# A change to a kernel

A Trainium2 kernel in raw Bass. Each change is traced through the code before it is run; then its result is given, and at the end why.

## The inputs

From the reference program:

~~~python
D_MODEL = 1024
BATCH = 1
SEQ = 128
DEPTH = 1
DEC_BATCH = 1
DEC_SEQ = 512
PAST_LEN = 128
GRID_W = 64
Q_BLOCK = 128
RMS_EPS = 1e-6
ROPE_THETA = 10000.0
N_MOD = 6
H_A = 8
KV_A = 2
HD_A = 128
H_B = 8
Q_LORA = 256
KV_LORA = 128
NOPE_B = 128
ROPE_B = 64
VD_B = 128
N_EXPERTS = 64
TOP_K = 8
N_GROUPS = 8
TOPK_GROUPS = 4
D_EXPERT = 256
D_SHARED = 256
ROUTED_SCALE = 2.5
EXPERT_BLOCK = 128
IN_SIZES = (H_A * HD_A, KV_A * HD_A, KV_A * HD_A, Q_LORA, KV_LORA, ROPE_B, D_MODEL, D_MODEL)
D_IN = H_A * HD_A + 2 * KV_A * HD_A + Q_LORA + KV_LORA + ROPE_B + 2 * D_MODEL
kernel_name = 'hybrid_gqa_mla_moe_diffusion_step'
~~~

The reference program's inputs, by name, type and shape:

~~~text
x_prompt: float32 [1, 128, 1024]
x_sample: float32 [1, 512, 1024]
c: float32 [1, 1024]
cache_gqa_k: float32 [1, 1, 2, 128, 128]
cache_gqa_v: float32 [1, 1, 2, 128, 128]
cache_mla_ckv: float32 [1, 1, 128, 128]
cache_mla_krope: float32 [1, 1, 128, 64]
c_ctx: float32 [1024]
w_mod: float32 [1, 1024, 6144]
b_mod: float32 [1, 6144]
norm1_g: float32 [1, 1024]
norm2_g: float32 [1, 1024]
w_in: float32 [1, 1024, 4032]
gqa_qn: float32 [1, 128]
gqa_kn: float32 [1, 128]
mla_qa_g: float32 [1, 256]
mla_kva_g: float32 [1, 128]
w_qb: float32 [1, 256, 1536]
w_kvb: float32 [1, 128, 2048]
mla_qn_nope: float32 [1, 128]
mla_qn_rope: float32 [1, 64]
mla_kn_nope: float32 [1, 128]
mla_kn_rope: float32 [1, 64]
w_oa: float32 [1, 1024, 1024]
w_ob: float32 [1, 1024, 1024]
w_out: float32 [1, 1024, 1024]
w_router: float32 [1, 1024, 64]
router_bias: float32 [1, 64]
w_e1: float32 [1, 64, 1024, 256]
w_e3: float32 [1, 64, 1024, 256]
w_e2: float32 [1, 64, 256, 1024]
w_s1: float32 [1, 1024, 256]
w_s3: float32 [1, 1024, 256]
w_s2: float32 [1, 256, 1024]
~~~

## The kernel

This version passes the check below. Parts that the changes do not touch are left out, as marked.

~~~python
from contextlib import ExitStack
import numpy as np
import concourse.bass as bass
from concourse import mybir
F32 = mybir.dt.float32
F32R = mybir.dt.float32r
I32 = mybir.dt.int32
ALU = mybir.AluOpType
ACT = mybir.ActivationFunctionType
AX_X = mybir.AxisListType.X
AX_XY = mybir.AxisListType.XY
P = 128
D = 1024
SEQ, LAT, PAST = 128, 512, 128
TOK = SEQ + LAT
NT = TOK // P
KT = D // P
# ... lines 18 to 21 left out
HA, KVA, HD = 8, 2, 128
HB, QL, KVL, NOPE, ROPE, VD = 8, 256, 128, 128, 64, 128
KEYS = TOK + PAST
NK = KEYS // P
NE, TOPK, NG, TOPG = 64, 8, 8, 4
FE = 256
# ... lines 28 to 31 left out
RING = 4
# ... lines 33 to 42 left out
    def at(self, off, *shape, rows=P):
        n = int(np.prod(shape))
        t, base = (self.tensors[0], 0) if off < self.border else (self.tensors[1], self.border)
        v = t[0:rows, off - base:off - base + n]
        if len(shape) == 2:
            v = v.rearrange("p (a b) -> p a b", a=shape[0])
        if len(shape) == 3:
            v = v.rearrange("p (a b c) -> p a b c", a=shape[0], b=shape[1])
        return v
# ... lines 52 to 55 left out
def build(nc, I, O, S, ctx):
    def sb(name, shape, dt=F32):
        return ctx.enter_context(nc.sbuf_tensor(name, shape, dt))
    def sem(name):
        return ctx.enter_context(nc.semaphore(name))
    M_H, M_OA, M_OB, M_R, M_SC, M_TB = 0, 5120, 10240, 15360, 31744, 40320
    M_END = M_TB + 9728
    mem_at = -(-nc.sbuf_base // 32) * 32
    mem = Mem(sb("mem_h", [P, M_OA]), sb("mem", [P, M_END - M_OA]), M_OA)
# ... lines 65 to 68 left out
    cols = sb("cols", [P, 84])
    modc = sb("modc", [P, 16, 2])
    small = sb("small", [P, 128])
    nhalf = sb("nhalf", [P, 16])
    psum = ctx.enter_context(nc.psum_tensor("psum", [P, 4096], F32))
    def bank(b, n=1):
        return psum[:, b * 512:(b + n) * 512]
# ... lines 76 to 113 left out
    rows = mem.at(M_SC + 5120, 128, rows=84)
# ... lines 115 to 121 left out
    w_mod_v = I["w_mod"][0].rearrange("(k p) n -> p k n", p=P)
# ... lines 123 to 132 left out
    with nc.Block() as block:
        @block.sync
        def _(sp):
            def load_mod(c, half):
                k = half * KT // 2
                sp.dma_start(wmod[c][:, k:k + KT // 2, :], w_mod_v[:, k:k + KT // 2, c * 512:(c + 1) * 512])\
                  .then_inc(s_wm[2 * c + half], 16)
# ... lines 140 to 168 left out
        def _(pool):
            pool.memset(nhalf[:, :], -0.5).then_inc(s_p, 1)
            pool.memset(invlen[:, 0:2], 1.0 / HD).then_inc(s_p, 1)
            pool.memset(invlen[:, 2:3], 1.0 / QL).then_inc(s_p, 1)
            pool.memset(invlen[:, 3:4], 1.0 / KVL).then_inc(s_p, 1)
            pool.memset(invlen[:, 4:5], 1.0 / ROPE).then_inc(s_p, 1)
            pool.wait_ge(s_sqx, NT)
            pool.wait_ge(s_p, 5)
            pool.tensor_scalar(ss, ss, 1.0 / D, EPS, ALU.mult, ALU.add).then_inc(s_p, 1)
            pool.wait_ge(s_p, 6)
            pool.tensor_tensor(rstd, ss, nhalf[:, 0:NT], ALU.pow).then_inc(s_rstd, 1)
# ... lines 180 to 201 left out
        def _(dve):
# ... lines 203 to 220 left out
            for t in range(NT):
                y = min(t, 1)
                dve.wait_ge(s_xT, t + 1)
                for k in range(4):
                    ins = dve.tensor_scalar(hT[:, k, t * P:(t + 1) * P],
# ... lines 226 to 229 left out
        def _(pe):
# ... lines 231 to 234 left out
            for c in range(4):
                for k in range(KT):
                    if k % (KT // 2) == 0:
                        pe.wait_ge(s_wm[2 * c + min(k, 1)], 16)
                    mm = pe.matmul(bank(c)[0:2, :], cols[:, k:k + 9:8], wmod[c][:, k, :],
# ... lines 240 to 302 left out
    CHUNKS = (("q", 0, 512), ("kv", C_KA, 512), ("lat", C_CQ, 448), ("q", 512, 512))
    UNITS = [(c, t) for c in range(4) for t in range(NT)]
    GROUPS = {"q": 4, "kv": 2, "lat": 3}
    AHEAD = {1: (0, 3), 2: (3, 6), 3: (6, KT)}
    def project_mla(pe, h, t):
# ... lines 308 to 311 left out
        for k in range(2):
            mm = pe.matmul(pZ[:, 640 + t * ROPE:640 + (t + 1) * ROPE], cqT[:, k, t * P:(t + 1) * P],
# ... lines 314 to 321 left out
    with nc.Block() as block:
# ... lines 323 to 346 left out
        def _(pe):
            def project(i):
# ... lines 349 to 357 left out
                for k in range(KT):
                    if i == 0:
                        pe.wait_ge(s_wlP if k % 2 else s_wlV, k // 2 + 1)
                    xh, xl = hHi[:, k, t * P:(t + 1) * P], hLo[:, k, t * P:(t + 1) * P]
                    pe.matmul(out, xh, zHi[b][:, k, 0:w], start=(k == 0), stop=False)
                    pe.matmul(out, xl, zHi[b][:, k, 0:w], start=False, stop=False)
                    mm = pe.matmul(out, xh, zLo[b][:, k, 0:w], start=False, stop=(k == KT - 1))
                mm.then_inc(s_z, 1)
            def turn(i):
# ... lines 367 to 371 left out
                kind = CHUNKS[UNITS[i][0]][0]
# ... lines 373 to 391 left out
        def _(act):
# ... lines 393 to 399 left out
            def squares(i):
                c, t = UNITS[i]
                kind = CHUNKS[c][0]
# ... lines 403 to 415 left out
            def untangle(i):
                c, t = UNITS[i]
                kind = CHUNKS[c][0]
                act.wait_ge(s_zT, i + 1)
                ps = bank(4 + i % 2)
                if kind == "q":
                    h = 4 * (c // 3)
                    ins = act.activation(qT[:, h:h + 4, t * P:(t + 1) * P], ps.rearrange("p (h t) -> p h t", h=4),
                                         ACT.Copy)
                elif kind == "kv":
                    ins = take_keys(ps, key_col(t))
                else:
# ... lines 428 to 430 left out
                    ins = take_latent(ps, key_col(t))
# ... lines 432 to 454 left out
        def _(pool):
            def weights_lo(c, ks):
                w, b = CHUNKS[c][2], c % 2
                for k in ks:
                    pool.wait_ge(s_wh, KT * c + k + 1)
                    pool.tensor_tensor(zLo[b][:, k, 0:w], wz[b][:, k, 0:w], zHi[b][:, k, 0:w].bitcast(F32),
                                       ALU.subtract).then_inc(s_wlP, 1)
            weights_lo(0, range(1, KT, 2))
            for i, (c, t) in enumerate(UNITS):
                g = GROUPS[CHUNKS[c][0]]
                pool.wait_ge(s_zm, i + 1)
                pool.tensor_tensor(zrs[i % 2][:, 0:g], zss[i % 2][:, 0:g], nhalf[:, 0:g], ALU.pow).then_inc(s_zr, 1)
                if t in AHEAD and c < 3:
                    weights_lo(c + 1, range(*AHEAD[t]))
        @block.vector
        def _(dve):
# ... lines 471 to 482 left out
            def sums(i):
                c, t = UNITS[i]
                kind, g, ss, q = CHUNKS[c][0], GROUPS[CHUNKS[c][0]], zss[i % 2], zq[i % 2]
                dve.wait_ge(s_zq, i + 1)
                if kind == "lat":
                    for j, (a, w) in enumerate(((0, QL), (256, KVL), (384, ROPE))):
                        ins = dve.tensor_reduce(ss[:, j:j + 1], q[:, a:a + w], AX_X, ALU.add)
# ... lines 490 to 495 left out
            def apply(i):
                c, t = UNITS[i]
                kind, g, rs = CHUNKS[c][0], GROUPS[CHUNKS[c][0]], zrs[i % 2]
# ... lines 499 to 521 left out
                for a, b in ((0, h), (h, 0)):
                    ins = dve.tensor_tensor(r3[:, :, a:a + h], n3[:, :, b:b + h],
# ... lines 524 to 526 left out
            def lows(ps, col, keys, rope):
                if keys:
                    ins = dve.tensor_tensor(kLoA[:, :, col:col + P], ps[:, 0:256].rearrange("p (g t) -> p g t", g=KVA),
                                            kHiA[:, :, col:col + P].bitcast(F32), ALU.subtract)
                if rope:
                    ins = dve.tensor_tensor(krLo[:, col:col + P], ps[0:ROPE, 3 * P:4 * P],
# ... lines 533 to 550 left out
            for i in range(n):
# ... lines 552 to 556 left out
                if i == 2:
                    tables(CqB, CkB, CqB, gB, ROPE, SCALE_B)
                    tables(SqB, SkB, SqB, gB, ROPE, SCALE_B)
                    dve.sem_inc(s_gd, 1)
# ... lines 561 to 565 left out
    hz = mem.at(M_TB, 960)
    hq = mem.at(M_TB + 960, 1280)
    hr = mem.at(M_TB + 2240, 320)
    nmax = small[:, 48:53]
    rsum = small[:, 56:61]
    rinv = small[:, 64:69]
# ... lines 572 to 581 stand in the diff
            mem.at(M_TB + 4096, 2048).rearrange("p (q k n) -> p q k n", q=2, k=KT)]
    w_oa_v = I["w_oa"][0].rearrange("(k p) n -> p k n", p=P)
    w_ob_v = I["w_ob"][0].rearrange("(k p) n -> p k n", p=P)
    s_mwf = sem("s_mwf")
    def attend(kind, oT, q_of, k_of, v_of, at):
        mla = kind == "b"
        pr = [mem.at(at[b], 640) for b in range(2)]
        pT = mem.at(at[2], 5, LAT)
# ... lines 590 to 596 stand in the diff
        N = len(TILES)
        SB = 1 if mla else 2
        rT = [bank(7), pZ[:, 640:768]]
        def score_tile(n):
            b = 1 if mla else n % 2
            if TILES[n][1] == 0:
                return psum[:, 1024 * b:1024 * b + P]
            return psum[:, 1024 * b:1024 * (b + 1)].rearrange("p (a c) -> p a c", a=2)[:, :, 0:320]
# ... lines 605 to 610 left out
        with nc.Block() as block:
            if mla:
                @block.sync
                def _(sp):
# ... lines 615 to 636 stand in the diff
                    mm = project_mla(pe, h, t)
                    if t == NT - 1:
                        mm.then_inc(s["Z"], 1)
                def turn_q(h):
# ... lines 641 to 644 left out
                    if h:
                        pe.wait_ge(s["Ce"], h)
# ... lines 647 to 649 left out
                def scores(n):
                    h, t = TILES[n]
                    if t == 0 and mla:
                        pe.wait_ge(s["qe"], 3 * h + 3)
                        pe.wait_ge(s["ql"], 3 * h + 3)
                        pe.wait_ge(s["kl"], h + 1)
                    elif t == 0:
                        pe.wait_ge(s["ql"], h + 1)
# ... lines 658 to 662 left out
                    for a, (c, w) in enumerate([(0, P)] if t == 0 else [(P, 320), (P + 320, 320)]):
# ... lines 664 to 666 left out
                        mm = pe.matmul(o, qh[:, tok], kl[:, key], start=False, stop=not mla)
                        if mla:
                            pe.matmul(o, qs[:, tok], krHH[:, key], start=False, stop=False)
                            mm = pe.matmul(o, qs[0:ROPE, tok], krLo[:, key], start=False, stop=True)
                    mm.then_inc(s["S"], 1)
# ... lines 672 to 681 left out
                def values(n):
                    h, t = TILES[n]
                    v = v_of(h)
                    pe.wait_ge(s["TeV"], n + 1)
# ... lines 686 to 693 stand in the diff
                    if t == 1 and h:
                        pe.wait_ge(s["Oe"], h)
                    for j, kt in enumerate(KEY_TILES):
                        mm = pe.matmul(pO[:, (t - 1) * P:t * P], v[:, kt, :], pT[:, j, (t - 1) * P:t * P],
# ... lines 698 to 710 stand in the diff
                for n in range(N + 2):
                    if n < N:
                        h, t = TILES[n]
                        if mla and h + 1 < nh and t == NT - 1:
                            turn_q(h + 1)
                        scores(n)
                        if mla and h + 1 < nh and t == 0:
                            for p in range(NT):
                                project(h + 1, p)
                    if 1 <= n <= N:
# ... lines 721 to 728 stand in the diff
                    act.wait_ge(s["Z"], h + 1)
                    act.activation(hz[:, 0:960], pZ[:, 0:960], ACT.Square).then_inc(s["sq"], 1)
                def take_q(h):
                    act.wait_ge(s["QT"], h + 1)
                    qh, ql, qs = q_of(h)
                    act.activation(qh, pZ[:, 0:TOK], ACT.Copy, scale=qk_gain).then_inc(s["qe"], 1)
                    act.activation(qs[:, 4 * P:TOK], rT[1], ACT.Copy).then_inc(s["qe"], 1)
                    act.wait_ge(s["QR"], h + 1)
                    act.activation(qs[:, 0:4 * P], rT[0], ACT.Copy).then_inc(s["qe"], 1)
# ... lines 738 to 744 left out
                def take_p(n):
                    t = TILES[n][1]
                    act.wait_ge(s["T"], n + 1)
                    act.activation(pT[:, 4, (t - 1) * P:t * P], pT_ps[:, 512:640], ACT.Copy).then_inc(s["TeA"], 1)
# ... lines 749 to 772 left out
                def _(pool):
                    def keys(h):
                        kh, kl = k_of(h)
                        if h >= 2:
                            pool.wait_ge(s["S"], NT * (h - 1))
                        pool.tensor_copy(kh, kB[:, h, :]).then_inc(s["kh"], 1)
                        pool.wait_ge(s["kh"], h + 1)
                        pool.tensor_tensor(kl, kB[:, h, :], kh.bitcast(F32), ALU.subtract).then_inc(s["kl"], 1)
                    keys(0)
                    for h in range(nh):
                        pool.wait_ge(s["ms"], h + 1)
                        pool.tensor_tensor(hrs, hss, nhalf[:, 0:2 * NT], ALU.pow).then_inc(s["rs"], 1)
                        if h + 1 < nh:
                            keys(h + 1)
            else:
                @block.gpsimd
                def _(pool):
                    for h in range(nh):
                        qh, ql, _ = q_of(h)
                        if h >= 2:
                            pool.wait_ge(s["S"], NT * (h - 1))
                        pool.tensor_copy(qh, qT[:, h, :]).then_inc(s["qh"], 1)
                        pool.wait_ge(s["qh"], h + 1)
                        pool.tensor_tensor(ql, qT[:, h, :], qh.bitcast(F32), ALU.subtract).then_inc(s["ql"], 1)
            @block.vector
            def _(dve):
# ... lines 799 to 830 left out
                def remainder(h):
                    qh, ql, qs = q_of(h)
                    low = slice(ROPE, P)
                    dve.wait_ge(s["qe"], 3 * h + 2)
                    dve.scalar_tensor_tensor(out=ql, in0=pZ[:, 0:TOK], scalar=qk_gain, in1=qh.bitcast(F32),
                                             op0=ALU.mult, op1=ALU.subtract).then_inc(s["ql"], 1)
                    dve.tensor_tensor(qs[low, 4 * P:TOK], rT[1][low, :], qs[low, 4 * P:TOK].bitcast(F32), ALU.subtract)\
                       .then_inc(s["ql"], 1)
                    dve.wait_ge(s["qe"], 3 * h + 3)
                    dve.tensor_tensor(qs[low, 0:4 * P], rT[0][low, :], qs[low, 0:4 * P].bitcast(F32), ALU.subtract)\
                       .then_inc(s["ql"], 1)
                def maximum(n):
                    t = TILES[n][1]
                    dve.wait_ge(s["S"], n + 1)
# ... lines 845 to 854 left out
                def take_p(n):
                    t = TILES[n][1]
                    dve.wait_ge(s["T"], n + 1)
                    if t == 0:
                        dve.tensor_copy(pTc, pT_ps[:, 0:P]).then_inc(s["TeV"], 1)
# ... lines 860 to 876 stand in the diff
                    if n >= 1:
                        take_p(n - 1)
                    if n < N:
                        normalise(n)
                        h, t = TILES[n]
                        if mla and h + 1 < nh:
# ... lines 883 to 885 left out
                                scale(h + 1)
                            if t == 2:
# ... lines 888 to 901 stand in the diff
    qLoA = fp32r("qa_lo", M_OA, HA, TOK)
    attend("a", oA, lambda h: (qHiA[h % 2][:, :], qLoA[:, h, :], None),
           lambda h: (kHiA[:, h // (HA // KVA), :], kLoA[:, h // (HA // KVA), :]),
           lambda h: vA[:, :, h // (HA // KVA), :], (M_R + 8448, M_R + 9088, M_R))
    kB = mem.at(M_R, HB, KEYS)
    vB = mem.at(M_R + 6144, NK, HB, VD)
    kz = [mem.at(M_SC + 2048 + KEYS * b, KEYS) for b in range(2)]
    kn = [mem.at(M_SC + 2048 + KEYS * (2 + b), KEYS) for b in range(2)]
    kss = [small[:, 100 + 6 * b:106 + 6 * b] for b in range(2)]
    krs = [small[:, 112 + 6 * b:118 + 6 * b] for b in range(2)]
    names = ("kv", "sq", "ss", "ms", "rs", "kn", "v", "T", "e")
    sk = {n: nc.alloc_semaphore(name=f"s_k_{n}") for n in names}
    KV = NOPE + VD
    pKV = [psum[:, 1536 * b:1536 * (b + 1)].rearrange("p (k c) -> p k c", c=KV) for b in range(2)]
    pKT = psum[:, 3072:3072 + KEYS]
    with nc.Block() as block:
        @block.sync
        def _(sp):
            sp.dma_start(wqb, I["w_qb"][0].rearrange("(k p) n -> p k n", p=P)).then_inc(s_wqb, 16)
        @block.tensor
        def _(pe):
            pe.wait_ge(s_wkvb, 16)
            def expand(h, b, first=False):
                if not first:
                    pe.wait_ge(sk["v"], h)
                for kt in range(NK):
                    mm = pe.matmul(pKV[b][:, kt, :], ckvT[:, kt * P:(kt + 1) * P], wkvb[:, bass.ds(h * KV, KV)],
# ... lines 929 to 949 left out
        def _(act):
            def squares(h, b):
                act.wait_ge(sk["kv"], h + 1)
                act.activation(kz[b].rearrange("p (k d) -> p k d", k=NK), pKV[b][:, :, 0:NOPE], ACT.Square)\
                   .then_inc(sk["sq"], 1)
            def take_v(h, b):
                act.wait_ge(sk["kn"], h + 1)
                act.activation(vB[:, :, bass.ds(h, 1), :].rearrange("p k a d -> p k (a d)"), pKV[b][:, :, NOPE:KV],
                               ACT.Copy).then_inc(sk["v"], 1)
            act.sem_inc(sk["v"], 1)
            squares(0, 0)
            with act.Fori(0, HB // 2 - 1) as i:
                for b in range(2):
                    squares(2 * i + b + 1, 1 - b)
                    take_v(2 * i + b, b)
            squares(HB - 1, 1)
            take_v(HB - 2, 0)
            take_v(HB - 1, 1)
        @block.gpsimd
        def _(pool):
            with pool.Fori(0, HB // 2) as i:
                for b in range(2):
                    pool.wait_ge(sk["ms"], 2 * i + b + 1)
                    pool.tensor_tensor(krs[b], kss[b], nhalf[:, 0:NK], ALU.pow).then_inc(sk["rs"], 1)
# ... lines 974 to 1002 left out
    for b, o in enumerate((wkvb_at, mem_at + 4 * (M_SC + 1024))):
        qB.append([nc.alloc_sbuf_tensor_at(f"qb_{n}{b}", [P, TOK], F32R, offset=o + 4 * TOK * j)[:, :]
                   for j, n in enumerate(("hi", "lo", "rope"))])
    kHiB = [fp32r(f"kb_hi{b}", o, KEYS) for b, o in enumerate((M_TB + 8960, M_SC + 2944))]
    kLoB = fp32r("kb_lo", M_R, HB, KEYS)
    attend("b", oB, lambda h: qB[h % 2], lambda h: (kHiB[h % 2][:, :], kLoB[:, h, :]), lambda h: vB[:, :, h, :],
           (M_TB + 3200, M_SC + 3712, M_SC + 4352))
    HALF = TOK // 2
    def wparts(name, byte):
        return nc.alloc_sbuf_tensor_at(name, [P, 2, KT, P], F32R, offset=byte)
    oAHi, oALo = parts("oa_hi", mem_at + 4 * M_R), parts("oa_lo", mem_at + 4 * M_OA)
    oBHi, oBLo = parts("ob_hi", mem_at + 4 * M_OA), parts("ob_lo", mem_at + 4 * M_OB)
# ... lines 1015 to 1028 stand in the diff
            for phase in range(2):
                do(phase, 8 * phase, 0, 0)
                do(phase, 8 * phase + 1, 1, 1)
                with eng.Fori(1, KT // 2) as i:
                    for b in range(2):
# ... lines 1034 to 1055 stand in the diff
                        cols_ = slice(f * HALF, (f + 1) * HALF)
                        out = bank(4 * b + 2 * q + f)[:, 0:HALF]
                        for k in range(KT):
                            if isinstance(c, int) and j == 0 and f == 0 and q == 1:
                                pe.wait_ge(sg["xl"], 8 * phase + k + 1)
                            pe.matmul(out, whi[b][:, q, k, :], hi[:, k, cols_], start=(k == 0), stop=False)
                            pe.matmul(out, whi[b][:, q, k, :], lo[:, k, cols_], start=False, stop=False)
                            mm = pe.matmul(out, wlo[b][:, q, k, :], hi[:, k, cols_], start=False,
# ... lines 1064 to 1069 stand in the diff
                if isinstance(c, int) and c == 0:
                    act.wait_ge(s_mwf, 32)
# ... lines 1072 to 1075 left out
                for q in range(2):
                    act.activation(whi[b][:, q, :, :], wraw[b][:, q], ACT.Copy).then_inc(sg["wh"], 1)
# ... lines 1078 to 1083 stand in the diff
                    rows_hi(oAHi, oA)
                if isinstance(c, int) and c == 8:
                    act.wait_ge(sg["mm"], 8)
                    rows_hi(oBHi, oB)
                if not last:
# ... lines 1089 to 1098 stand in the diff
                with act.Fori(1, KT // 2 - phase) as i:
                    for b in range(2):
# ... lines 1101 to 1106 stand in the diff
                for q in range(2):
                    pool.wait_ge(sg["wh"], 2 * c + q + 1)
                    pool.tensor_tensor(wlo[b][:, q, :, :], wraw[b][:, q], whi[b][:, q, :, :].bitcast(F32),
                                       ALU.subtract).then_inc(sg["wl"], 1)
            over_chunks(pool, weights_lo)
        @block.vector
        def _(dve):
            def rows_lo(n, hi, lo, raw):
# ... lines 1115 to 1125 stand in the diff
                    m = mT[:, bass.ds(j, 1), f * HALF:(f + 1) * HALF].rearrange("p a t -> p (a t)")
                    y = bank(4 * b + 2 + f)[:, 0:HALF]
                    if phase == 0:
                        dve.tensor_tensor(m, sig[f], y, ALU.mult).then_inc(sg["m"], 1)
                    else:
                        dve.tensor_tensor(part[f], sig[f], y, ALU.mult).then_inc(sg["x"], 1)
                if phase == 1:
                    dve.wait_ge(sg["x"], 2 * c - 14)
# ... lines 1134 to 1139 stand in the diff
    modb = mem.at(M_OA, 8, D)
    h2T = hT
    x1 = mem.at(M_TB, NT, D)
    xres = [mem.at(M_TB + 5120 + 1024 * b, D) for b in range(2)]
    h2 = mem.at(M_TB + 7168, D)
    h2p = mem.at(M_TB + 8192, D)
    wr = mem.at(M_OB + 3072, KT, NE)
    rbias = mem.at(M_SC + 8392, NE)
    sc = mem.at(M_OB + 3584, NT, NE)
    RS1, RS2 = small[:, 0:1], small[:, 1:2]
    sel = mem.at(M_OB + 3904, NT, NE)
    wn = mem.at(M_OB + 4224, NT, NE)
    rsc = mem.at(M_OB + 4544, 576)
# ... lines 1153 to 1157 left out
    enum, gtri, pnum = cst[:, 256:320], cst[:, 320:384], cst[:, 384:385]
    triX, triI = cst[0:NE, 385:449], cst[0:NE, 449:513]
# ... lines 1160 to 1167 stand in the diff
    s_tin = sem("s_tin")
    s_tz = sem("s_tz")
# ... lines 1170 to 1172 left out
    s_modb = sem("s_modb")
# ... lines 1174 to 1178 left out
    sr = {n: sem(f"s_r_{n}") for n in names}
    sh = {n: sem(f"s_sh_{n}") for n in ("h", "si", "g", "T", "te", "y", "ye")}
    def shared_up(pe, t, out):
        for k in range(KT):
            mm = pe.matmul(out.rearrange("p (a n) -> p a n", a=2), h2T[:, k, t * P:(t + 1) * P],
# ... lines 1184 to 1188 left out
    def select(dve, t):
# ... lines 1190 to 1192 left out
        for g in range(NG):
            ins = dve.max(gm8[:, g, :], bia[:, g * 8:g * 8 + 8])
# ... lines 1195 to 1213 left out
        dve.sem_inc(s_sel, 1)
# ... lines 1215 to 1217 left out
        chain(dve.tensor_scalar(wn[:, t, :], wn[:, t, :], wsum, ROUTED_SCALE, ALU.mult, ALU.mult))
        select_chain[0] = chain.n
# ... lines 1220 to 1229 stand in the diff
            sp.dma_start(cst[:, :], I["route_consts"]).then_inc(s_cst, 16)
            for a, n in enumerate(("w_s1", "w_s3")):
                sp.dma_start(w13[SH][:, a], I[n][0].rearrange("(k p) n -> p k n", p=P)).then_inc(s_shw, 16)
            sp.dma_start(w2[SH], I["w_s2"][0].rearrange("(f p) n -> p f n", p=P)).then_inc(s_shw, 16)
# ... lines 1234 to 1236 left out
            sp.dma_start(S["slots"].rearrange("(p n) w -> p n w", n=NBLK), tabs[:, 0:NBLK, :]).then_inc(s_tin, 16)
            for t in range(NT):
                if t >= 1 and t + 1 < NT:
                    sp.wait_ge(sr["x"], 2 * t)
                    sp.dma_start(xres[(t + 1) % 2], I["x_sample"][0, t * P:(t + 1) * P, :])\
                      .then_inc(s_xr[(t + 1) % 2], 16)
                sp.wait_ge(sr["hp"], t + 1)
# ... lines 1244 to 1258 stand in the diff
                if t >= 1:
                    pe.wait_ge(sr["teV"], t)
                    pe.wait_ge(sr["teA"], t)
                for k in range(KT):
                    tr = pe.transpose(bank(4, 2)[:, k * P:(k + 1) * P], h2[:, k * P:(k + 1) * P], ident[:, :])
                tr.then_inc(sr["T"], 1)
            def router(t):
                if t == 0:
                    pe.wait_ge(s_wr, 16)
                pe.wait_ge(sr["teV"], t + 1)
                pe.wait_ge(sr["teA"], t + 1)
                if t >= 1:
                    pe.wait_ge(sr["sc"], t)
                for k in range(KT):
                    mm = pe.matmul(bank(6)[:, t * NE:(t + 1) * NE], h2T[:, k, t * P:(t + 1) * P], wr[:, k, :],
                                   start=(k == 0), stop=(k == KT - 1))
                mm.then_inc(sr["lg"], 1)
# ... lines 1276 to 1285 left out
        def _(act):
            for t in range(NT):
                act.wait_ge(sr["x"], 2 * t + 2)
                if t >= 1:
                    act.wait_ge(sr["hp"], t)
                    act.wait_ge(s_hp, 16 * t)
                act.activation(h2p, x1[:, t, :], ACT.Square, accum_out=RS1).then_inc(sr["sq"], 1)
                act.wait_ge(sr["h"], 2 * t + 2)
                act.activation(h2p.rearrange("q (k p) -> q k p", k=KT), h2.rearrange("q (p k) -> q k p", k=KT),
                               ACT.Copy).then_inc(sr["hp"], 1)
                act.wait_ge(sr["T"], t + 1)
                act.activation(h2T[:, 4:8, t * P:(t + 1) * P], bank(5).rearrange("p (k t) -> p k t", k=4), ACT.Copy)\
                   .then_inc(sr["teA"], 1)
                act.wait_ge(sr["lg"], t + 1)
                act.activation(sc[:, t, :], bank(6)[:, t * NE:(t + 1) * NE], ACT.Sigmoid).then_inc(sr["sc"], 1)
        @block.gpsimd
        def _(pool):
            for t in range(NT):
                pool.wait_ge(sr["sq"], t + 1)
                pool.tensor_scalar(RS1, RS1, 1.0 / D, EPS, ALU.mult, ALU.add).then_inc(sr["ms"], 1)
                pool.wait_ge(sr["ms"], t + 1)
# ... lines 1307 to 1313 stand in the diff
                y = min(t, 1)
                dve.wait_ge(sr["a"], t + 1)
                dve.wait_ge(s_xr[t % 2], 16 * (t // 2 + 1))
                dve.tensor_tensor(x1[:, t, :], bank(2 * (t % 2), 2), modb[:, 2 + y, :], ALU.mult)\
# ... lines 1318 to 1323 stand in the diff
                    dve.wait_ge(sr["hp"], t)
                dve.scalar_tensor_tensor(out=h2, in0=x1[:, t, :], scalar=RS2, in1=modb[:, 4 + y, :],
                                         op0=ALU.mult, op1=ALU.mult).then_inc(sr["h"], 1)
                dve.wait_ge(sr["h"], 2 * t + 1)
                dve.tensor_tensor(h2, h2, modb[:, 6 + y, :], ALU.add).then_inc(sr["h"], 1)
                if 1 <= t < NT - 1:
                    select(dve, t - 1)
                dve.wait_ge(sr["T"], t + 1)
                dve.tensor_copy(h2T[:, 0:4, t * P:(t + 1) * P], bank(4).rearrange("p (k t) -> p k t", k=4))\
                   .then_inc(sr["teV"], 1)
# ... lines 1334 to 1367 left out
    s_w13 = [sem(f"s_w13_{u}") for u in range(RING)]
    s_w2 = [sem(f"s_w2_{u}") for u in range(RING)]
    w13_src = [I[n][0].rearrange("e (p k) n -> p e k n", k=KT) for n in ("w_e1", "w_e3")]
    w2_src = I["w_e2"][0].rearrange("e (p f) n -> p e f n", p=P)
    def load_w13(sp, n, u):
        for a in range(2):
            sp.dma_start(w13[u][:, a], w13_src[a][:, bass.ds(n, 1)].rearrange("p e k n -> p (e k) n"))\
              .then_inc(s_w13[u], 16)
    def load_w2(sp, n, u):
        sp.dma_start(w2[u], w2_src[:, bass.ds(n, 1)].rearrange("p e f n -> p (e f) n")).then_inc(s_w2[u], 16)
    xg = [mem.at(B0 + 768 + 1024 * b, D) for b in range(2)]
    yb = [mem.at(M_H + 4096, D), mem.at(B0 + 2816, D)]
# ... lines 1380 to 1386 stand in the diff
    gi = [sb(f"gi{b}", [P, 1], I32) for b in range(2)]
    si = [sb(f"si{b}", [P, 1], I32) for b in range(2)]
    names = ("gi", "si", "Tx", "xh", "xl", "h13", "l13", "u", "sl", "g", "Th", "te", "y", "ye", "z")
# ... lines 1390 to 1394 left out
    pX, pH, pG, pY = psum[:, 0:1024], bank(2), bank(3), psum[:, 2048:3072]
# ... lines 1396 to 1398 left out
    with nc.Block() as block:
        @block.sync
        def _(sp):
            for u in range(SH):
                load_w13(sp, u, u)
                load_w2(sp, u, u)
            sp.wait_ge(s_zero, 1)
            for t in range(NT):
                sp.dma_start(S["sums1"][t * P:(t + 1) * P, :], xg[1]).then_inc(s_acc0, 16)
            for t in range(NT - 1):
                sp.wait_ge(sh["ye"], t + 1)
                sp.dma_start(S["sums"][t * P:(t + 1) * P, :], ysh[:, t, :]).then_inc(s_acc, 16)
            sp.wait_ge(s_tsc, 16 * NT * TOPK)
            sp.dma_start(tabs[:, 0:NBLK, :], S["slots"].rearrange("(r a n) w -> a r n w", a=16, n=NBLK))\
              .then_inc(s_tab, 16)
            sp.wait_ge(sh["ye"], NT)
            sp.dma_start(S["sums"][(NT - 1) * P:NT * P, :], ysh[:, NT - 1, :]).then_inc(s_acc, 16)
        @block.tensor
        def _(pe):
# ... lines 1418 to 1422 left out
            def down(t):
# ... lines 1424 to 1426 left out
                for c in range(2):
                    for f in range(2):
                        mm = pe.matmul(bank(2 + c), gT[:, f, :], w2[SH][:, f, c * 512:(c + 1) * 512],
# ... lines 1430 to 1445 left out
            mm = place(NT - 1, NT - 1)
# ... lines 1447 to 1461 left out
        def _(act):
            def silu(t):
                act.wait_ge(sh["h"], t + 1)
                act.activation(hs, up_bank(t)[:, 0:FE], ACT.Silu).then_inc(sh["si"], 1)
            silu(0)
            for t in range(NT):
                act.wait_ge(sh["T"], t + 1)
                act.activation(gT.rearrange("p f t -> p (f t)"), bank(1)[:, 0:256], ACT.Copy).then_inc(sh["te"], 1)
                if t + 1 < NT:
                    act.wait_ge(sh["g"], t + 1)
                    silu(t + 1)
                act.wait_ge(sh["y"], t + 1)
                act.activation(ysh[:, t, :], bank(2, 2), ACT.Copy).then_inc(sh["ye"], 1)
# ... lines 1475 to 1554 left out
    with nc.Block() as block:
# ... lines 1556 to 1636 left out
        def _(pe):
# ... lines 1638 to 1641 left out
            def step(n, i, u, guard):
# ... lines 1643 to 1647 left out
                def down():
# ... lines 1649 to 1653 left out
                    for c in range(2):
                        cs = slice(c * 512, (c + 1) * 512)
                        for f in range(2):
                            mm = pe.matmul(pY[:, cs], gT[:, f, :], w2[v][:, f, cs], start=(f == 0), stop=(f == 1))
# ... lines 1658 to 1663 left out
                def up():
                    pe.wait_ge(se["xl"], 2 * n + 2)
                    pe.wait_ge(se["l13"], 2 * n + 2)
                    for k in range(KT):
                        mm = thrice(pH.rearrange("p (a n) -> p a n", a=2), xHi[:, k, :], xLo[:, k, :],
# ... lines 1669 to 1758 left out
        def _(sp):
            for t in range(NT):
                sp.dma_start(yt[:, t, :], sums[0][t * P:(t + 1) * P, :]).then_inc(s_yt[t], 16)
                sp.dma_start(yt1[:, t, :], sums[1][t * P:(t + 1) * P, :]).then_inc(s_yt[t], 16)
        @block.scalar
        def _(act):
            for t in range(NT):
                act.wait_ge(s_cc, t + 1)
                dst = O["yp"][0] if t == 0 else O["ys"][0, (t - 1) * P:t * P, :]
                act.dma_start(dst, yt[:, t, :]).then_inc(s_fin, 16)
            act.wait_ge(s_fin, 16 * NT)
        @block.vector
        def _(dve):
            for t in range(NT):
                r = yt[:, t, :]
                dve.wait_ge(s_yt[t], 32)
                dve.tensor_tensor(r, r, yt1[:, t, :], ALU.add).then_inc(s_cb, 1)
                dve.wait_ge(s_cb, 2 * t + 1)
                dve.tensor_tensor(r, r, g2b[:, min(t, 1), :], ALU.mult).then_inc(s_cb, 1)
                dve.wait_ge(s_cb, 2 * t + 2)
                dve.tensor_tensor(r, r, x1[:, t, :], ALU.add).then_inc(s_cc, 1)
# ... lines 1780 to 1818 left out
def kernel(**inputs):
# ... lines 1820 to 1822 left out
    arrays, ins = {}, {}
    for name, a in [(n, inputs[n]) for n in _INS] + list(constants().items()):
        a = np.ascontiguousarray(a)
        arrays[f"in_{name}"] = a
# ... lines 1827 to 1833 stand in the diff
        "sums1": nc.dram_tensor("sums1", [TOK, D], F32, kind="Internal").ap(),
    }
    program(nc, ins, outs, scratch)
    r = run_bass_kernel_spmd(nc, [arrays], core_ids=[0])
    return tuple(r.results[0][f"out_{n}"] for n, _ in _OUTS)
~~~

## The check

Each version is built for the chip and then run in the instruction-level simulator with its race detector on. The run must end, and the outputs must be finite and agree with the reference within bounds. A version can fail by a data race, a semaphore race, a deadlock, NaN or inf, wrong values, a read of memory that it has not written, or a refusal by the build. The simulator fills memory that was never written with NaN and refuses most reads of bytes that still belong to an earlier tile.

## Change 1, to the kernel above

~~~diff
--- before.py
+++ after.py
@@ -572,10 +572,6 @@
     hss = small[:, 72:82]
     hrs = small[:, 88:98]
     MODS = 4
-    wmh = mem.at(M_R + 3072, KT, 512)
-    modrow = mem.at(M_OB, MODS * D, rows=2)
-    gainrow = mem.at(M_OB + MODS * D, D, rows=2)
-    pM = bank(7)[0:2, :]
     s_mrow = sem("s_mrow")
     KEY_TILES = [1, 2, 3, 4, 5]
     wraw = [wkvb.rearrange("p (q k n) -> p q k n", q=2, k=KT),
@@ -590,7 +586,7 @@
         pTc = mem.at(at[2] + 2560, P)
         names = ("S", "nm", "exp", "ri", "pn", "T", "TeV", "TeA", "O", "Oe", "C", "Ce") + (
             ("Z", "sq", "ss", "ms", "rs", "qn", "rot", "q", "QT", "QR", "qe", "ql", "kh", "kl") if mla else
-            ("qh", "ql", "wmA", "wmB", "br", "Ma", "Mb", "Me", "mr"))
+            ("qh", "ql"))
         s = {n: nc.alloc_semaphore(name=f"s_{kind}_{n}") for n in names}
         nh = HA
         TILES = [(h, t) for h in range(nh) for t in range(NT)]
@@ -615,22 +611,6 @@
                     sp.wait_ge(s["S"], NT * (nh - 1))
                     for q, w, c in ((0, w_in_v, C_GA), (1, w_oa_v, 0)):
                         sp.dma_start(wraw[0][:, q], w[:, :, c:c + P]).then_inc(s_mwf, 16)
-            else:
-                @block.sync
-                def _(sp):
-                    sp.dma_start(modrow, I["b_mod"][:, 2 * D:6 * D].to_broadcast([2, MODS * D])).then_inc(s["br"], 16)
-                    sp.dma_start(gainrow, I["norm2_g"].to_broadcast([2, D])).then_inc(s["br"], 16)
-                    for h in range(nh):
-                        c = 2 * D + 512 * h
-                        for half, (done, got) in enumerate((("Ma", "wmA"), ("Mb", "wmB"))):
-                            k = 4 * half
-                            if h:
-                                sp.wait_ge(s[done], h)
-                            sp.dma_start(wmh[:, k:k + 4, :], w_mod_v[:, k:k + 4, c:c + 512]).then_inc(s[got], 16)
-                    sp.wait_ge(s["mr"], 1)
-                    sp.dma_start(S["mod_rows"].rearrange("(v y) d -> y v d", y=2),
-                                 modrow.rearrange("y (v d) -> y v d", v=MODS)).then_inc(s_mrow, 16)
-                    sp.wait_ge(s_mrow, 16)
             @block.tensor
             def _(pe):
                 def project(h, t):
@@ -686,8 +666,6 @@
                     if t == 0:
                         if h:
                             pe.wait_ge(s["Ce"], h)
-                            if not mla:
-                                pe.wait_ge(s["Me"], h)
                         pe.matmul(pC, v[:, 0, :], pTc, start=True, stop=True).then_inc(s["C"], 1)
                         return
                     pe.wait_ge(s["TeA"], late(n))
@@ -698,13 +676,6 @@
                                        start=(j == 0), stop=(j == 4))
                     if t == NT - 1:
                         mm.then_inc(s["O"], 1)
-                def modulation(h, part):
-                    pe.wait_ge(s["wmA" if part == 0 else "wmB"], 16 * (h + 1))
-                    if part == 0:
-                        pe.wait_ge(s["Ce"], h + 1)
-                    for k in range(4 * part, 4 * part + 4):
-                        mm = pe.matmul(pM, cols[:, k:k + 9:8], wmh[:, k, :], start=(k == 0), stop=(k == KT - 1))
-                    mm.then_inc(s["Ma" if part == 0 else "Mb"], 1)
                 if mla:
                     pe.sem_inc(s["Z"], 1)
                     turn_q(0)
@@ -721,8 +692,6 @@
                         turn_p(n - 1)
                     if n >= 2:
                         values(n - 2)
-                    if n < N and t >= 3 and not mla:
-                        modulation(h, t - 3)
             @block.scalar
             def _(act):
                 def squares(h):
@@ -860,17 +829,11 @@
                     else:
                         dve.tensor_copy(pT[:, 0:4, (t - 1) * P:t * P],
                                         pT_ps[:, 0:512].rearrange("p (j q) -> p j q", j=4)).then_inc(s["TeV"], 1)
-                def take_mod(h):
-                    dve.wait_ge(s["Mb"], h + 1)
-                    row = modrow[:, h * 512:(h + 1) * 512]
-                    dve.tensor_tensor(row, row, pM, ALU.add).then_inc(s["Me"], 1)
                 if mla:
                     sums(0)
                     scale(0)
                     rotate(0)
                     remainder(0)
-                else:
-                    dve.wait_ge(s["br"], 32)
                 for n in range(N + 1):
                     if n < N:
                         maximum(n)
@@ -888,14 +851,6 @@
                                 rotate(h + 1)
                             if t == 3:
                                 remainder(h + 1)
-                        if not mla and t == 0 and h:
-                            take_mod(h - 1)
-                if not mla:
-                    take_mod(nh - 1)
-                    dve.wait_ge(s["Me"], nh)
-                    row = modrow[:, 2 * D:3 * D]
-                    dve.scalar_tensor_tensor(out=row, in0=row, scalar=1.0, in1=gainrow, op0=ALU.add, op1=ALU.mult)\
-                       .then_inc(s["mr"], 1)
         nc.clear_and_free_semaphores(list(s.values()))
         nc.all_engine_barrier()
     qHiA = [fp32r(f"qa_hi{b}", M_R + 7168 + 640 * b, TOK) for b in range(2)]
@@ -1015,14 +970,20 @@
     mT = mem.at(M_R + 6144, KT, TOK)
     whi = [wparts(f"w_hi{b}", mem_at + 4 * (M_TB + 2048 * b)) for b in range(2)]
     wlo = [wparts("w_lo0", wkvb_at), wparts("w_lo1", mem_at + 4 * (M_TB + 4096))]
-    wout = mem.at(M_SC + 1024, KT - 1, D)
-    wout7 = mem.at(M_R + 11264, 1, D)
+    wout = [mem.at(M_R + D * k, D) for k in range(6)] + [mem.at(M_SC + 6144, D), mem.at(M_R + 11264, D)]
+    MC = MODS * D // 16
+    wmh = [mem.at(M_SC + 2048 + 2048 * b, KT, MC) for b in range(2)]
+    macc = [[mem.at(M_TB + 7424 + 2 * MC * b + MC * y, MC) for y in range(2)] for b in range(2)]
+    brow = [mem.at(M_TB + 8448 + MC * b, MC) for b in range(2)]
+    mrow = [mem.at(M_TB + 8960 + MC * b, MC, rows=2) for b in range(2)]
+    pick = small[:, 124:127]
+    s_wmh = [sem(f"s_wmh{b}") for b in range(2)]
     w_out_v = I["w_out"][0].rearrange("(k p) n -> p k n", p=P)
     sig = [mem.at(M_TB + 6144 + HALF * f, HALF) for f in range(2)]
     part = [mem.at(M_TB + 6784 + HALF * f, HALF) for f in range(2)]
     s_mw = [sem(f"s_mw{b}") for b in range(2)]
     s_wout = sem("s_wout")
-    names = ("wh", "wl", "xh", "xl", "g", "mm", "sig", "x", "m")
+    names = ("wh", "wl", "xh", "xl", "g", "mm", "sig", "x", "m", "set", "mac", "ma", "mo")
     sg = {n: nc.alloc_semaphore(name=f"s_g_{n}") for n in names}
     with nc.Block() as block:
         def over_chunks(eng, do):
@@ -1034,22 +995,40 @@
                         do(phase, 2 * i + 8 * phase + b, 2 * i + b, b)
         @block.sync
         def _(sp):
+            def load_mod(c, b):
+                if not (isinstance(c, int) and c < 2):
+                    sp.wait_ge(sg["ma"], c - 1)
+                sp.dma_start(wmh[b], w_mod_v[:, :, bass.ds(c * MC + 2 * D, MC)]).then_inc(s_wmh[b], 16)
+                sp.dma_start(brow[b][0:1, :], I["b_mod"][:, bass.ds(c * MC + 2 * D, MC)]).then_inc(s_wmh[b], 16)
             def load(phase, c, j, b):
                 if isinstance(c, int) and c == 0:
+                    sp.wait_ge(sg["set"], 5)
+                    load_mod(0, 0)
                     return
                 if not (isinstance(c, int) and c == 1):
                     sp.wait_ge(sg["mm"], c - 1)
                 for q, (w, o) in enumerate((((w_in_v, C_GA), (w_oa_v, 0)), ((w_in_v, C_GB), (w_ob_v, 0)))[phase]):
                     sp.dma_start(wraw[b][:, q], w[:, :, bass.ds(j * P + o, P)]).then_inc(s_mw[b], 16)
-                if isinstance(c, int) and c == 1:
-                    sp.dma_start(wout, w_out_v[:, 0:KT - 1, :]).then_inc(s_wout, 16)
-                    sp.dma_start(wout7, w_out_v[:, KT - 1:KT, :]).then_inc(s_wout, 16)
+                load_mod(c, b)
+                if isinstance(c, int) and c == 9:
+                    for k in range(KT):
+                        sp.dma_start(wout[k], w_out_v[:, k, :]).then_inc(s_wout, 16)
             over_chunks(sp, load)
         @block.tensor
         def _(pe):
+            def gather_mod(c, b):
+                pe.wait_ge(sg["ma"], c)
+                for f in range(2):
+                    out = bank(4 * b + f)[0:2, HALF:HALF + MC // 2]
+                    for y in range(2):
+                        mm = pe.matmul(out, pick[:, 1 - y:3 - y], macc[1 - b][y][:, f * MC // 2:(f + 1) * MC // 2],
+                                       start=(y == 0), stop=(y == 1))
+                return mm
             def chunk(phase, c, j, b):
                 if not (isinstance(c, int) and c < 2):
                     pe.wait_ge(sg["m"], 2 * c - 2)
+                if not (isinstance(c, int) and c == 0):
+                    gather_mod(c, b)
                 for q, (hi, lo) in enumerate((((hHi, hLo), (oAHi, oALo)), ((hHi, hLo), (oBHi, oBLo)))[phase]):
                     pe.wait_ge(sg["wl"], 2 * c + q + 1)
                     for f in range(2):
@@ -1064,6 +1043,8 @@
                                            stop=(k == KT - 1))
                     mm.then_inc(sg["g" if q == 0 else "mm"], 1)
             over_chunks(pe, chunk)
+            pe.wait_ge(sg["m"], 30)
+            gather_mod(16, 0).then_inc(sg["g"], 1)
         @block.scalar
         def _(act):
             def weights_hi(c, b):
@@ -1078,6 +1059,15 @@
             def rows_hi(hi, raw):
                 for k in range(KT):
                     act.activation(hi[:, k, :], raw[:, k, :], ACT.Copy).then_inc(sg["xh"], 1)
+            def take_mod(c, b):
+                if not (isinstance(c, int) and c < 3):
+                    act.wait_ge(s_mrow, 16 * c - 32)
+                act.activation(mrow[1 - b].rearrange("p (a n) -> p a n", a=2),
+                               psum[0:2, 2048 * b:2048 * b + 1024].rearrange("p (a n) -> p a n", a=2)
+                               [:, :, HALF:HALF + MC // 2], ACT.Copy).then_inc(sg["mo"], 1)
+            def store_mod(c, b):
+                act.wait_ge(sg["mo"], c)
+                act.dma_start(S["mod_rows"][:, bass.ds(c * MC - MC, MC)], mrow[1 - b]).then_inc(s_mrow, 16)
             def do(phase, c, j, b, last=False):
                 if isinstance(c, int) and c == 0:
                     weights_hi(0, 0)
@@ -1089,10 +1079,13 @@
                     weights_hi(c + 1, 1 - b)
                 act.wait_ge(sg["g"], c + 1)
                 if not (isinstance(c, int) and c == 0):
+                    take_mod(c, b)
                     act.wait_ge(sg["m"], 2 * c)
                 for f in range(2):
                     ins = act.activation(sig[f], bank(4 * b + f)[:, 0:HALF], ACT.Sigmoid)
                 ins.then_inc(sg["sig"], 1)
+                if not (isinstance(c, int) and c == 0):
+                    store_mod(c, b)
             for phase in range(2):
                 do(phase, 8 * phase, 0, 0)
                 do(phase, 8 * phase + 1, 1, 1)
@@ -1101,6 +1094,9 @@
                         do(phase, 2 * i + 8 * phase + b, 2 * i + b, b)
             do(1, 14, 6, 0)
             do(1, 15, 7, 1, last=True)
+            act.wait_ge(sg["g"], 17)
+            take_mod(16, 0)
+            store_mod(16, 0)
         @block.gpsimd
         def _(pool):
             def weights_lo(phase, c, j, b):
@@ -1115,11 +1111,25 @@
                 for k in range(KT):
                     dve.wait_ge(sg["xh"], 8 * n + k + 1)
                     dve.tensor_tensor(lo[:, k, :], raw[:, k, :], hi[:, k, :].bitcast(F32), ALU.subtract).then_inc(sg["xl"], 1)
+            def accumulate(c, b):
+                dve.wait_ge(s_wmh[b], 16 * c + 32 - 16 * b)
+                for k in range(KT):
+                    for y in range(2):
+                        if k:
+                            dve.wait_ge(sg["mac"], 16 * c + 2 * k + y - 1)
+                        ins = dve.scalar_tensor_tensor(out=macc[b][y], in0=wmh[b][:, k, :],
+                                                       scalar=cols[:, k + 8 * y:k + 8 * y + 1],
+                                                       in1=brow[b] if k == 0 else macc[b][y],
+                                                       op0=ALU.mult, op1=ALU.add)
+                        ins.then_inc(sg["mac"], 1)
+                dve.wait_ge(sg["mac"], 16 * c + 16)
+                dve.sem_inc(sg["ma"], 1)
             def combine(phase, c, j, b):
                 if isinstance(c, int) and c == 0:
                     rows_lo(0, oAHi, oALo, oA)
                 if isinstance(c, int) and c == 8:
                     rows_lo(1, oBHi, oBLo, oB)
+                accumulate(c, b)
                 dve.wait_ge(sg["sig"], c + 1)
                 dve.wait_ge(sg["mm"], c + 1)
                 for f in range(2):
@@ -1134,6 +1144,10 @@
                     for f in range(2):
                         m = mT[:, bass.ds(j, 1), f * HALF:(f + 1) * HALF].rearrange("p a t -> p (a t)")
                         dve.tensor_tensor(m, m, part[f], ALU.add).then_inc(sg["m"], 1)
+            for b in range(2):
+                dve.memset(brow[b], 0.0).then_inc(sg["set"], 1)
+            for v in range(3):
+                dve.memset(pick[:, v:v + 1], float(v == 1)).then_inc(sg["set"], 1)
             over_chunks(dve, combine)
     nc.clear_and_free_semaphores(list(sk.values()) + list(sg.values()))
     nc.all_engine_barrier()
@@ -1160,8 +1174,10 @@
     recs = mem.at(M_SC + 8192, NT * TOPK, 4).bitcast(I32)
     kidx = mem.at(M_SC + 8352, NT * TOPK).bitcast(I32)
     tabs = mem.at(M_TB + 9288, NBLK + RING + 1, 4).bitcast(I32)
-    w13 = [mem.at(M_R + 6144 * ((u + 1) % RING), 2, KT, FE) for u in range(RING)]
-    w2 = [mem.at(M_R + 6144 * ((u + 1) % RING) + 4096, 2, D) for u in range(RING)]
+    SLOT = (1, 0, 3, 2)
+    w13 = [mem.at(M_R + 6144 * SLOT[u], 2, KT, FE) for u in range(RING)]
+    w2 = [mem.at(M_R + 6144 * SLOT[u] + 4096, 2, D) for u in range(RING)]
+    gainb = mem.at(M_SC + 2048, D)
     SH = RING - 1
     s_cst = sem("s_cst")
     s_rec = sem("s_rec")
@@ -1220,10 +1236,12 @@
     with nc.Block() as block:
         @block.sync
         def _(sp):
-            sp.wait_ge(s_mrow, 16)
+            sp.wait_ge(s_mrow, 16 * 16)
             sp.dma_start(xres[0], I["x_prompt"][0]).then_inc(s_xr[0], 16)
             for r, a in enumerate((2, 3, 6, 7, 4, 5, 0, 1)):
-                sp.dma_start(modb[:, a, :], S["mod_rows"][r:r + 1, :].to_broadcast([P, D])).then_inc(s_modb, 16)
+                row = S["mod_rows"][r % 2:r % 2 + 1, r // 2 * D:(r // 2 + 1) * D]
+                sp.dma_start(modb[:, a, :], row.to_broadcast([P, D])).then_inc(s_modb, 16)
+            sp.dma_start(gainb, I["norm2_g"].to_broadcast([P, D])).then_inc(s_modb, 16)
             sp.dma_start(xres[1], I["x_sample"][0, 0:P, :]).then_inc(s_xr[1], 16)
             sp.dma_start(wr, I["w_router"][0].rearrange("(k p) n -> p k n", p=P)).then_inc(s_wr, 16)
             sp.dma_start(rbias, I["router_bias"].to_broadcast([P, NE])).then_inc(s_rb, 16)
@@ -1244,15 +1262,14 @@
                 sp.dma_start(S["h2"][t * P:(t + 1) * P, :], h2p).then_inc(s_hp, 16)
         @block.tensor
         def _(pe):
-            pe.wait_ge(s_wout, 32)
+            pe.wait_ge(s_wout, 16 * KT)
             def out_proj(t):
                 if t >= 2:
                     pe.wait_ge(sr["x"], 2 * (t - 2) + 2)
                 for c in range(2):
                     for k in range(KT):
                         mm = pe.matmul(bank(2 * (t % 2) + c), mT[:, k, t * P:(t + 1) * P],
-                                       (wout[:, k, c * 512:(c + 1) * 512] if k < KT - 1 else
-                                        wout7[:, 0, c * 512:(c + 1) * 512]), start=(k == 0), stop=(k == KT - 1))
+                                       wout[k][:, c * 512:(c + 1) * 512], start=(k == 0), stop=(k == KT - 1))
                 mm.then_inc(sr["a"], 1)
             def turn(t):
                 pe.wait_ge(sr["h"], 2 * (t + 1))
@@ -1307,7 +1324,7 @@
                 pool.tensor_tensor(RS2, RS1, nhalf[:, 0:1], ALU.pow).then_inc(sr["rs"], 1)
         @block.vector
         def _(dve):
-            dve.wait_ge(s_modb, 16 * 8)
+            dve.wait_ge(s_modb, 16 * 9)
             dve.wait_ge(s_rb, 16)
             dve.wait_ge(s_cst, 16)
             for t in range(NT):
@@ -1318,6 +1335,11 @@
                    .then_inc(sr["x"], 1)
                 dve.wait_ge(sr["x"], 2 * t + 1)
                 dve.tensor_tensor(x1[:, t, :], x1[:, t, :], xres[t % 2], ALU.add).then_inc(sr["x"], 1)
+                if t == 0:
+                    for a in (4, 5):
+                        dve.scalar_tensor_tensor(out=modb[:, a, :], in0=modb[:, a, :], scalar=1.0, in1=gainb,
+                                                 op0=ALU.add, op1=ALU.mult).then_inc(sr["c"], 1)
+                    dve.wait_ge(sr["c"], 2)
                 dve.wait_ge(sr["rs"], t + 1)
                 if t >= 1:
                     dve.wait_ge(sr["T"], t)
@@ -1380,7 +1402,7 @@
     def halves(name, byte, *shape):
         return nc.alloc_sbuf_tensor_at(name, [P, *shape], F32R, offset=byte)
     wHi13 = [halves(f"e_whi13_{b}", mem_at + 4 * o, 2, KT, FE) for b, o in enumerate((M_H, M_OA + 2048))]
-    ring_at = [mem_at + 4 * (M_R + 6144 * ((u + 1) % RING)) for u in range(RING)]
+    ring_at = [mem_at + 4 * (M_R + 6144 * SLOT[u]) for u in range(RING)]
     wLo13 = [halves(f"e_wlo13_{u}", ring_at[u], 2, KT, FE) for u in range(RING)]
     xHi, xLo = halves("e_xhi", wkvb_at, KT, P), halves("e_xlo", wkvb_at + 4 * 1024, KT, P)
     held = sb("held", [1, 2])
@@ -1827,7 +1849,7 @@
         ins[name] = nc.dram_tensor(f"in_{name}", a.shape, mybir.dt.from_np(a.dtype), kind="ExternalInput").ap()
     outs = {n: nc.dram_tensor(f"out_{n}", s, F32, kind="ExternalOutput").ap() for n, s in _OUTS}
     scratch = {
-        "mod_rows": nc.dram_tensor("mod_rows", [8, D], F32, kind="Internal").ap(),
+        "mod_rows": nc.dram_tensor("mod_rows", [2, 4 * D], F32, kind="Internal").ap(),
         "h2": nc.dram_tensor("h2", [TOK, D], F32, kind="Internal").ap(),
         "slots": nc.dram_tensor("slots", [P * NBLK, 4], I32, kind="Internal").ap(),
         "sums": nc.dram_tensor("sums", [TOK, D], F32, kind="Internal").ap(),
~~~

### Trace

1. Hunks in order.
 - Attend "a" loses `wmh`, `modrow`, `gainrow`, `pM`, the semaphores wmA, wmB, br, Ma, Mb, Me, mr, its sync program, `modulation` and `take_mod`.
 - Gate block: `wout` becomes eight rows at M_R+1024k (k<6), M_SC+6144 and M_R+11264. New are `wmh`, `macc`, `brow`, `mrow`, `pick`, `s_wmh[2]` and sg set/mac/ma/mo. There are new programs on sync, PE, ACT and DVE.
 - Router: `SLOT`, `gainb`, `s_mrow` wait 256, nine `s_modb` loads, the (1+x)*gain product on DVE through `sr["c"]`.
 - Expert ring: `ring_at` follows `SLOT`. `mod_rows` becomes [2, 4096].

2. Removed waits. "Me" protected `pM` in bank 7 and `br` protected `modrow`; both users go with them. PE's remaining `pe.wait_ge(s["Ce"], h)` still guards `pC`. The sync program of attend "a" disappears whole. Nothing else in the printed lines waits on the removed names.

3. Space in the gate block. MC = 4*1024/16 = 256. `macc` is M_TB+7424..8448, `brow` 8448..8960, `mrow` 8960..9472, below 9728. `part` ends at 6784+640 = 7424. `wmh` is M_SC+2048..6144 and `wout[6]` starts at 6144. `pick` is small 124:127; `krs` ends at 124. No overlap there.

4. Does `wout` 0..4 overwrite `oAHi` (M_R..M_R+5120) too early? It loads at `c == 9`, after `sp.wait_ge(sg["mm"], c - 1)`, value 8. Eight increments mean all of phase 0 has been multiplied, and phase 1 reads `oBHi`. `mT` begins at M_R+6144, where `wout[5]` ends. Closed by that wait.

5. Loads of w_mod. `brow` and `pick` are set by five memsets, and sync waits `sg["set"]` 5 before the first DMA. `accumulate` waits `16 * c + 32 - 16 * b`: c=0 gives 32, c=1 gives 32, c=2 gives 64, c=15 gives 256. Each buffer receives two DMAs of 16 per use, so the values are complete totals. Can the next use's DMAs fill them? `load_mod(c, b)` first waits `sg["ma"]` c-1, so `accumulate(c-2)` has ended before that buffer's semaphore rises again.

6. `accumulate` chain. At (k,y) the wait is 16c+2k+y-1; the previous write of `macc[b][y]` is instruction 2(k-1)+y, count 2k+y-1. Last: 16c+16, then `sem_inc(ma)`. Overwriting at c needs PE's gather of c-2, issued in chunk c-1; DVE passed `sg["mm"]` ≥ c in combine(c-1), which follows that gather. Ordered.

7. PSUM. `gather_mod` writes bank(4b+f)[0:2, 320:448], ending at 448 < 512. For c≥2, PE has waited `m` ≥ 2c-2, so chunk c-2's sigmoid and its earlier `take_mod` on ACT are done. The gather's start clears bits in that bank and quadrant, but no group is open, and its two matmuls end before the projection starts. `take_mod` waits `g` ≥ c+1; matmuls complete in program order, so the gather is finished. The tail waits `m` 30, covering chunk 14, and raises `g` to 17, matched by `act.wait_ge(sg["g"], 17)`. `pick` gives [1,0] for y=0 and [0,1] for y=1, so the rows and the bias in partition 0 are right.

8. Deadlock? Chunk 1 needs `ma` 1, from `accumulate(0)`, whose load needs only `set`. Chunk 9 needs `ma` 9, after `rows_lo(1)`, fed by ACT once `mm` is 8. Neither closes a cycle.

9. Staging rows out. `take_mod(c, b)` writes `mrow[1 - b]`, and `store_mod(c, b)` issues `act.dma_start(... mrow[1 - b]).then_inc(s_mrow, 16)`. The guard is `act.wait_ge(s_mrow, 16 * c - 32)` for c≥3. Is one semaphore enough for two buffers?
 - c=1: write mrow[0], issue store 1. No wait.
 - c=2: write mrow[1], issue store 2. No wait on `s_mrow`.
 - c=3: wait `s_mrow` ≥ 16, then overwrite mrow[0]. Store 1 must be complete. Stores 1 and 2 have both been issued, up to 32 increments.

10. Does anything order store 2's increments after store 1's completion? Between them ACT waits on `g`, `m`, `mo` and the weight semaphores, none raised by a store. Both are on the ACT queue, but the Trainium skill's DMA page says completion is not FIFO per issuing engine, and that two DMAs in flight on one semaphore can let a wait pass before the earlier has landed. So the 16 at c=3 can be met by store 2, or by a mixture. At c=9 the wait is 112 with 8 stores issued (128); at c=16 it is 224 with 15 issued (240). The same defect recurs on every trip. The consequence would be overwriting a row still being read. By contrast `s_wmh` has one semaphore per buffer.

11. Router. The wait 256 is the sum of all 16 stores, so it is sound. Row r%2, columns (r//2)*1024 reproduce the old "(v y)" order, and a=4,5 are the gained rows, v=2. `gainb` at M_SC+2048..3072 stays clear of slot 2, which ends at M_SC+2048 (M_R+12288+6144). The shared weights thus miss `wout`, `mT` and `gainb`. `tabs` at M_TB+9288 overlaps mrow[1]; sync and DVE pass behind the 256, while the line first writing `tabs` is left out.

12. `sr["c"]` relies on a names line that is left out, and whether `chain` counts on the same semaphore is not printed. It runs after the gate block in any case.

13. Ranking. The wait at c=3 is met first, in phase 0, and its ambiguity exists on every schedule since two unordered stores always share `s_mrow`. The resulting overwrite of `mrow` is only possible, not certain, because almost two chunks separate the uses. The forecast is a semaphore race reported on `s_mrow`; the unseen `sr["c"]` use is a later, weaker doubt.

Verdict before the run: it fails with a semaphore race (chance of passing: 14 in 100).

### Result

The version failed with a semaphore race.

~~~text
SemaphoreRace: Activation (I-6507) waits for semaphore $158 s_mrow >= 16, which can be met by Activation (I-6461) (incremented it to 16) and also by Activation (I-6497) (incremented it to 32): on hardware the wait may pass after either.
~~~

## Trying a fix

Steps 9 and 10 found this. Store 1 (I-6461) raises `s_mrow` to 16 and store 2 (I-6497) to 32, and I-6507 waits for 16 while both may be in flight. A repair must make the guard count every store issued: 16 * (c - 1).

~~~diff
--- before.py
+++ after.py
@@ -1062,5 +1062,5 @@
             def take_mod(c, b):
                 if not (isinstance(c, int) and c < 3):
-                    act.wait_ge(s_mrow, 16 * c - 32)
+                    act.wait_ge(s_mrow, 16 * c - 16)
                 act.activation(mrow[1 - b].rearrange("p (a n) -> p a n", a=2),
                                psum[0:2, 2048 * b:2048 * b + 1024].rearrange("p (a n) -> p a n", a=2)
~~~

Before `take_mod(c, b)`, stores 1 to c-1 are issued, so 16 * c - 16 is their whole total. The loop starts at c=2, where the guard waits for 16, so no two stores are in flight together; c=1 needs none. The last store makes 256, as sync expects. No store waits on another engine, so no cycle arises. The main risk is a hidden second fault, such as the extra counts on `sr["c"]`, whose other uses are left out. Chance of passing: 76 in 100.

The patched version passed the check.

The pass confirms that `16 * c - 16`, the whole issued total, ends the race. The patched version was not run on a chip. It adds more order than needed: `take_mod` now also waits for the other buffer's store, so two stores never overlap. So "must" in the try is too strict: a pair of semaphores at `s_mrow = sem("s_mrow")`, one for each `mrow` buffer, would keep that overlap, with sync waiting for 128 on each. "No store waits on another engine" is false: ACT issues each behind `sg["g"]` and `sg["m"]`. Other uses of `sr["c"]` were a guess at left-out lines.

## Why change 1 failed

The deciding rule is in the Trainium skill's DMA page: with two DMAs in flight on one semaphore, a wait for part of their total can pass before the earlier has landed. A semaphore for each buffer, or a wait that counts all the stores issued, avoids that here. Before the change one store read `modrow`, and `sp.wait_ge(s_mrow, 16)` was its whole total.

A chip is exposed too (not run). By that page a two-row store would use k = 2 engines, and the sequencer posts the other 14 at once; two stores give 28, past 16 before either lands.

The trace in hindsight. The forecast of the trace was right, and steps 9 and 10 decided it. The recounts hold: 112 against 128 at c=9, 224 against 240 at c=16.

One detail of step 9 is false: at c=2 there is a wait on `s_mrow`. On ACT c=2 comes from the `Fori` loop, where c is not a Python int, so `isinstance(c, int) and c < 3` does not skip the wait; it is for 16 * 2 - 32 = 0 and holds nothing back, so the conclusion stands. That same line is why the one-line patch also takes effect at c=2, with a wait for 16.

Step 12 and the `tabs` remark in step 11 rested on left-out lines (the names list, `chain`, the first writer of `tabs`). The patched version leaves those places alone and passes, so the check raises nothing there; the chip stays unsettled on them.

To carry over. When a change stages DMA stores through two alternating buffers, compare each reuse wait with the total increments issued on that semaphore by then; if more than the awaited value has been issued, and nothing orders the extra increments after the awaited ones, give each buffer its own semaphore, or wait for the whole total at the price of the overlap.
